# A change to a kernel

A Trainium2 kernel in raw Bass. Each change is traced through the code before it is run; then its result is given, and at the end why.

## The inputs

From the reference program:

~~~python
D_MODEL = 1024
BATCH = 1
SEQ = 512
DEPTH = 1
MEM_LEN = 256
ROPE_THETA = 10000.0
EPS = 1e-6
Q_BLOCK = 128
DSA_HEADS = 8
DSA_HEAD_DIM = 64
IDX_HEADS = 8
IDX_DIM = 64
TOPK_MAX = 256
MLA_HEADS = 8
MLA_NOPE = 64
MLA_ROPE = 32
MLA_QK = MLA_NOPE + MLA_ROPE
MLA_V = 64
MLA_Q_RANK = 256
MLA_KV_RANK = 128
MEM_HEADS = 4
MEM_HEAD_DIM = 64
N_GROUPS = 4
EXPERTS_PER_GROUP = 4
N_EXPERTS = N_GROUPS * EXPERTS_PER_GROUP
TOPK_IN_GROUP = 2
D_EXPERT = 256
DSA_WIDTH = DSA_HEADS * DSA_HEAD_DIM
MLA_WIDTH = MLA_HEADS * MLA_V
IN_SIZES = (DSA_WIDTH, DSA_HEAD_DIM, DSA_HEAD_DIM, IDX_HEADS * IDX_DIM, IDX_DIM, IDX_HEADS,
            MLA_Q_RANK, MLA_KV_RANK, MLA_ROPE, D_MODEL, D_MODEL)
IN_OFFSETS = tuple(int(v) for v in np.cumsum(IN_SIZES)[:-1])
N_IN = int(sum(IN_SIZES))
DEPTH_2 = 2
HEAD_DIM = 64
ROPE_DIM = HEAD_DIM // 4
ROPE_THETA_2 = 500000.0
FOX_HEADS = D_MODEL // (2 * HEAD_DIM)
NSA_HEADS = D_MODEL // (2 * HEAD_DIM)
NSA_KV_GROUPS = 2
CMP_BLOCK = 32
def setup_inputs(seed=0):
    out = dict(first_inputs(seed))
    for name, value in second_inputs(seed + 1).items():
        if name != "x":
            out[name + "_2"] = value
    return out
def setup_inputs(seed=0):
    import zlib
    import numpy as np
    out = dict(_drawn_inputs(seed))
    spreads = {}
    factors = {'dsa_q_norm_g': 8.0,
     'dsa_k_norm_g': 5.503,
     'mla_cq_norm_g': 7.129,
     'mla_ckv_norm_g': 7.236,
     'mla_q_norm_g': 8.0,
     'mla_k_norm_g': 7.876,
     'mem_x_norm_g': 5.473,
     'mem_q_norm_g': 7.843,
     'mem_k_norm_g': 8.0,
     'ev_cmp_pos_k_2': 200.0,
     'ev_cmp_pos_v_2': 78.064,
     'od_lambda_2': 8.0,
     'od_subln_g_2': 200.0,
     'moe_norm_g': 7.529,
     'moe_expert_bias': 8.0,
     'sandwich_g_2': 3.141,
     'mem_norm_g_2': 20.501}
    for name, (base, spread) in spreads.items():
        noise = np.random.default_rng([zlib.crc32(name.encode()), seed]).standard_normal(out[name].shape)
        drawn = base * np.exp(spread * noise) if base else spread * noise
        out[name] = __import__('jax').numpy.asarray(drawn.astype(out[name].dtype))
    for name, factor in factors.items():
        out[name] = (out[name] * factor).astype(out[name].dtype)
    return out
~~~

## The kernel

This version passes the check below. Parts that the changes do not touch are left out, as marked.

~~~python
import math
from collections import deque
from contextlib import ExitStack
import numpy as np
import concourse.bass as bass
import concourse.mybir as mybir
from concourse.alu_op_type import AluOpType as ALU
F32 = mybir.dt.float32
F32R = mybir.dt.float32r
I32 = mybir.dt.int32
ACT = mybir.ActivationFunctionType
AX = mybir.AxisListType.X
T = 512
NQ = 4
# ... lines 15 to 18 left out
LOWEST = -3e38
LAM_INIT = 0.8 - 0.6 * math.exp(-0.3)
NCMP = 31
# ... lines 22 to 25 left out
NBLK = 7
# ... lines 27 to 39 left out
def spread_cols(a, b):
    return tuple(h + k for h in range(a, b, 64) for k in SPREAD)
# ... lines 42 to 94 left out
    ident = np.eye(128, dtype=np.float32)
# ... lines 96 to 159 left out
        slots, before = rotation_of([HALVES_X if self.routed[m] else HALVES for m in halves])
        self.half = dict(zip(halves, slots))
        self.before = {m: None if b is None else halves[b] for m, b in zip(halves, before)}
# ... lines 163 to 174 left out
    users, slots, before = {}, [], []
# ... lines 176 to 188 left out
    def done(self, *key):
        if not key:
            self.steps += 1
            key = ("step", self.name, self.steps)
        name = f"{key[0]}_{self.name}"
        self.count[name] = self.count.get(name, 0) + 1
        self.plan.at[key] = (name, self.count[name])
        self.last = key
        return self.plan.sem(name), 1
# ... lines 198 to 205 left out
    def wait_ge(self, *key):
        key = key or self.last
        if key not in self.plan.at:
            assert self.plan.dry, key
            return
        name, value = self.plan.at[key]
        if value > self.seen.get(name, 0):
            self.seen[name] = value
            self.e.wait_ge(self.plan.sem(name), value)
    def take(self, pool, *key):
        i, after = self.pools[pool].popleft()
        for k in after:
            self.wait_ge(*k)
        self.plan.slot[key] = i
        return i
    def give(self, pool, key, *after):
        self.pools[pool].append((self.plan.slot[key], after))
    def set_apart(self, pool, other, n):
        self.pools[other] = deque(self.pools[pool].popleft() for _ in range(n))
    def put_back(self, pool, other):
        self.pools[pool].extend(self.pools.pop(other))
# ... lines 227 to 236 left out
class Kernel:
    def __init__(self, nc, ctx, dram):
        self.nc, self.dram = nc, dram
        self.plan = Plan(nc, ctx)
        def sb(name, shape, dt=F32):
            return ctx.enter_context(nc.sbuf_tensor(name, shape, dt))
# ... lines 243 to 256 left out
        with ExitStack() as own:
            def ob(name, shape, dt=F32):
                return own.enter_context(nc.sbuf_tensor(name, shape, dt))
# ... lines 260 to 270 left out
        self.S = sb("Sb", [128, 2, NQ, T])
        self.PT = sb("PT", [128, NQ, T])
        self.PTf = self.PT[:, :, :].rearrange("p a b -> p (a b)")
        self.O = sb("O", [128, NQ, T])
        self.sel = sb("sel", [128, 3, T])
        self.tab = sb("tab", [128, 4, T])
        self.ta = sb("ta", [128, NTA, T])
        self.td = sb("td", [128, NTD, T])
        self.small = sb("small", [128, NSMALL])
        self.const = sb("const", [128, NCONST])
        self.R = sb("R", [128, T])
# ... lines 282 to 285 left out
        self.banks = [ctx.enter_context(nc.psum_tensor(f"ps{i}", [128, T], F32))[:, :] for i in range(8)]
        self.ACC = self.banks[NBANK]
        self.ident, self.ones, self.blk = self.cs("ident"), self.cs("ones"), self.cs("blk")
# ... lines 289 to 302 left out
    def bank(self, *key):
        return self.banks[self.plan.slot.get(key, 0)]
    def tan(self, *key):
        return self.ta[:, self.plan.slot.get(key, 0), :]
    def tdn(self, *key):
        return self.td[:, self.plan.slot.get(key, 0), :]
# ... lines 309 to 312 left out
    def h(self, st):
        return [(self.hh[:, k, :], self.hl[:, k, :], [("hi", st, k), ("lo", st, k)]) for k in range(DC)]
# ... lines 315 to 343 left out
def ahead(K, me, key=None):
    if key in K.plan.tile or key is None:
        split_to(K, me, K.plan.reach[K.plan.tile[key] if key else 0])
# ... lines 347 to 380 left out
    end = b + 1
# ... lines 382 to 388 left out
def linear(K, me, key, name, layer, columns, src, m=128, n=T, row0=0, after=None, pool="ps"):
    bank = K.banks[me.take(pool, *key)]
# ... lines 391 to 393 left out
        last, end = k == len(src) - 1, padded(K, b) and not K.plan.dry
# ... lines 395 to 418 left out
def linear_group(K, me, specs, src, norm=None):
    banks = [K.banks[me.take("ps", *key)] for key, *_ in specs]
    for k, (hi, lo, ready) in enumerate(src):
        first, last = k == 0, k == len(src) - 1
# ... lines 423 to 427 left out
        for bank, (key, name, layer, columns, m) in zip(banks, specs):
# ... lines 429 to 440 left out
        for bank, (b, end), (key, name, layer, columns, m) in zip(banks, blocks, specs):
# ... lines 442 to 451 left out
def column_sums(K, me, acc, sq, key, first, last, rows=128, ncol=T, nh=1):
# ... lines 453 to 462 left out
def spread_root(K, me, key, s, inv, after, rows=128, ncol=T, nh=1):
    bank = K.banks[me.take("ps", *key)]
# ... lines 465 to 511 left out
def last_squares_pe(K, me, st):
    if paced(st):
        me.wait_ge("root", K.norm_before[st])
        me.wait_ge("sqa", st, DC - 2)
        column_sums(K, me, K.ACC, K.tan("sq", st, 0), ("ssk", st, DC - 2), True, False)
    else:
        me.wait_ge("sq", st, DC - 2)
        column_sums(K, me, K.ACC, K.tan("sq", st, DC - 2), ("ssk", st, DC - 2), False, False)
    me.wait_ge("sq", st, DC - 1)
    column_sums(K, me, K.ACC, K.tan("sq", st, DC - 1), ("ss", st), False, True)
def root_act(K, me, st, acc, summed, width, ncol=T, nh=1):
# ... lines 523 to 525 left out
    me.e.activation(s, summed_columns(acc, ncol, nh), ACT.Sqrt, bias=K.eps, scale=1.0 / width).then_inc(*me.done("root", st))
    me.give("sa", ("stat", st), ("bc", st))
def root_dve(K, me, st, ncol=T, nh=1):
# ... lines 529 to 547 left out
def norm_spread_pe(K, me, st):
    spread_root(K, me, ("bc", st), K.rt[:, :], ("inv", st), [("R", st)])
def norm_act(K, me, st):
    i = me.take("sa", "stat", st)
    me.wait_ge("ss", st)
    me.e.activation(K.stat[:, i, 0:NQ], summed_columns(K.ACC), ACT.Sqrt, bias=K.eps, scale=1.0 / D).then_inc(*me.done("root", st))
    me.give("sa", ("stat", st), ("inv", st))
def norm_dve(K, me, st):
    norm_root_dve(K, me, st)
    norm_spread_dve(K, me, st)
# ... lines 558 to 565 left out
def hi_act(K, me, key, hi, src, *ready):
    for r in ready:
        me.wait_ge(*r)
    me.e.activation(hi, src, ACT.Copy).then_inc(*me.done("hi", *key))
def lo_of(K, me, key, hi, lo, src):
    me.wait_ge("hi", *key)
    me.e.tensor_tensor(lo, src, hi.bitcast(F32), ALU.subtract).then_inc(*me.done("lo", *key))
def rotate_pe(K, me, st, n, xn, rows, rmat):
    bank = K.banks[me.take("ps", "rot", st, n)]
# ... lines 575 to 585 left out
def swap_act(K, me, st, n):
    i = me.take("ta", "swap", st, n)
    me.wait_ge("xh", st, n)
    for r in range(0, 128, 32):
        at = r + 32 if r % 64 == 0 else r - 32
        me.e.activation(K.ta[r:r + 32, i, :], K.tdn("xh", st, n)[at:at + 32, :], ACT.Copy).then_inc(*me.done("swap", st, n))
    me.give("ta", ("swap", st, n), ("tok", st, n))
def swap_dve(K, me, st, n, tb):
    swapped = K.tan("swap", st, n)
    me.wait_ge("swap", st, n)
    me.wait_ge("tab", tb)
    me.e.tensor_tensor(swapped, swapped, K.tab[:, tb % 4 + 1, :], ALU.mult).then_inc(*me.done("u", st, n))
def swap_pool(K, me, st, n, dst, tb, war):
    me.wait_ge("xh", st, n)
    me.wait_ge("tab", tb)
    for k in war:
        me.wait_ge(*k)
    me.e.tensor_tensor(dst, K.tdn("xh", st, n), K.tab[:, tb % 4, :], ALU.mult).then_inc(*me.done("cosine", st, n))
    me.wait_ge("u", st, n)
    me.wait_ge("cosine", st, n)
    me.e.tensor_tensor(dst, dst, K.tan("swap", st, n), ALU.add).then_inc(*me.done("tok", st, n))
def item(cols_, dst, rows=128, norm=None, rope=None, m=128, **kw):
    return dict(cols=cols_, dst=dst, rows=rows, norm=norm, rope=rope, m=m, **kw)
def heads_pe(K, me, st, weight, src, items, norm, group, done=False, values=None):
# ... lines 610 to 622 left out
        it = items[n]
# ... lines 624 to 649 left out
def heads_act(K, me, st, items, norm, group, done=False):
    n_ = len(items)
    if group > 1 and not done:
        ahead(K, me, ("L", st, group - 1))
        norm_act(K, me, norm)
    for step in range(n_ + 3):
        if step < n_:
            ahead(K, me, ("L", st, step))
        n = step - 3
        if 0 <= n < n_ and items[n]["rope"] is not None:
            swap_act(K, me, st, n)
        n = step - 1
        if 0 <= n < n_ and items[n]["norm"]:
            rows = items[n]["rows"]
            i = me.take("ta", "sq", st, n)
            me.wait_ge("L", st, n)
            me.e.activation(K.ta[0:rows, i, :], K.bank("L", st, n)[0:rows, :], ACT.Square).then_inc(*me.done("sq", st, n))
            me.give("ta", ("sq", st, n), ("ss", (st, n)))
        n = step - 2
        if 0 <= n < n_ and items[n]["norm"]:
            scaled_root_act(K, me, (st, n), items[n]["norm"][0], items[n].get("late"))
            if "late" in items[n]:
                continue
            i = me.take("ta", "rk", st, n)
            me.wait_ge("bc", (st, n))
            me.e.activation(K.ta[:, i, :], K.bank("bc", (st, n)), ACT.Copy).then_inc(*me.done("rk", st, n))
            me.give("ta", ("rk", st, n), ("xh", st, n))
def scaled_var_dve(K, me, st, acc, norm, width, nh=1):
# ... lines 678 to 688 left out
def scaled_root_act(K, me, st, nh=1, late=None):
# ... lines 690 to 698 left out
def heads_dve(K, me, st, items, norm, group, done=False, values=None):
# ... lines 700 to 733 left out
                me.e.tensor_tensor(dst, src[0:rows, :], K.R[0:rows, :], ALU.mult).then_inc(*me.done("xh", st, n))
# ... lines 735 to 743 left out
def heads_pool(K, me, st, items):
    n_ = len(items)
    for step in range(n_ + 3):
        if step < n_:
            ahead(K, me, ("L", st, step))
        n = step - 3
        if 0 <= n < n_ and items[n]["rope"] is not None:
            it = items[n]
            swap_pool(K, me, st, n, it["dst"], it["rope"], it.get("war", ()))
def values_turn_pe(K, me, st, items, n, ntile, pool="ps"):
    m = items[n]["m"]
    bank = K.banks[me.take(pool, "turn", st, n)]
    me.wait_ge("vc", st, n)
    for i in range(ntile):
        tp = me.e.transpose(bank[:, m * i:m * i + m], K.tan("vc", st, n)[0:m, 128 * i:128 * i + 128], K.ident[0:m, 0:m])
    tp.then_inc(*me.done("turn", st, n))
    me.give(pool, ("turn", st, n), ("val", st, n))
def values_pe(K, me, st, items, ntile=NQ, ticks=0):
# ... lines 762 to 765 left out
            linear(K, me, ("L", st, step), it["weight"], it.get("layer", 0), it["cols"], it["src"], it["m"], 128 * ntile,
                   after=[("vc", st, step)])
# ... lines 768 to 771 left out
def values_copy_act(K, me, st, items, n, ntile):
    m = items[n]["m"]
    i = me.take("ta", "vc", st, n)
    me.wait_ge("L", st, n)
    me.e.activation(K.ta[0:m, i, 0:128 * ntile], K.bank("L", st, n)[0:m, 0:128 * ntile], ACT.Copy).then_inc(
        *me.done("vc", st, n))
    me.give("ta", ("vc", st, n), ("turn", st, n))
def values_act(K, me, st, items, ntile=NQ, ticks=0):
# ... lines 780 to 787 left out
def values_out_dve(K, me, st, items, n, ntile, norm=None):
    m = items[n]["m"]
    dst, src = items[n]["dst"], by_tile(K.bank("turn", st, n)[:, 0:m * ntile], ntile)
    me.wait_ge("turn", st, n)
    for k in items[n].get("war", ()):
        me.wait_ge(*k)
    if norm:
        me.wait_ge("inv", norm)
        me.e.tensor_tensor(dst, src, bc(K.rt[:, :], m), ALU.mult).then_inc(*me.done("val", st, n))
    else:
        me.e.tensor_copy(dst, src).then_inc(*me.done("val", st, n))
def values_dve(K, me, st, items, ntile=NQ, ticks=0, norm=None):
# ... lines 800 to 807 left out
def values_pool(K, me, st, items, ticks=0):
# ... lines 809 to 873 left out
    it = pair[0]
# ... lines 875 to 890 left out
        for pk, pack in enumerate(packs(it)):
# ... lines 892 to 902 left out
    it = pair[0]
    bank = K.ACC
# ... lines 905 to 911 left out
        pk, c0 = pack_of(it, j)
# ... lines 913 to 918 left out
    bank = K.banks[me.take("ps", "rb", a, p)]
# ... lines 920 to 930 left out
def attention_pool(K, me, a, items, ticks=0):
# ... lines 932 to 937 left out
    for pk, w in enumerate(pack_sizes(it)):
# ... lines 939 to 946 left out
                me.e.tensor_copy(dst, src).then_inc(*me.done("PT", a, p, h, pk))
# ... lines 948 to 964 left out
                me.e.tensor_tensor_reduce(probs(K, a, p, h, i)[:, 0:w], bank[:, c], it["mask"](i), 1.0, LOWEST, ALU.add, ALU.max,
                                          mx).then_inc(*me.done("max", a, p, h, i))
# ... lines 967 to 975 left out
    me.e.tensor_scalar(batch_of(s[:, 8:16], it, b), batch_of(s[:, 0:8], it, b), -it["scale"], 1e28, ALU.mult,
                       ALU.min).then_inc(*me.done("nm", a, p, b))
# ... lines 978 to 1013 left out
def pt_free(a, p, first):
    return [("pv", a, p - 1)] if p >= 1 else list(first)
def attention_pe(K, me, a, items, ticks=0):
# ... lines 1017 to 1031 left out
def attention_act(K, me, a, items, first=(), pt_first=(), ticks=0):
# ... lines 1033 to 1046 left out
def attention_dve(K, me, a, items, first=(), pt_first=(), ticks=0):
# ... lines 1048 to 1088 left out
    K.o_last[c] = key
def causal(q, k, scale, v, tok, v_tok, c, mask=None, add=False, extra=None, **kw):
# ... lines 1091 to 1118 left out
def angle_table(K, me, tb, j, pos, scratch, free, war=()):
# ... lines 1120 to 1151 left out
            me.e.tensor_scalar(r, r, 3.1415925, -3.1415925, ALU.min, ALU.max).then_inc(*me.done("turns", tb, odd))
# ... lines 1153 to 1175 left out
        me.e.tensor_scalar(acc, acc, -2e38, NEG, ALU.is_ge, ALU.mult).then_inc(*me.done("mask", i))
# ... lines 1177 to 1188 left out
def head_sums(K, me, acc, sq, key, column, ones, first=False, last=False, rows=slice(0, 128)):
# ... lines 1190 to 1194 left out
    bank = K.banks[me.take("ps", "bc", "mlak", n)]
# ... lines 1196 to 1204 left out
    bank = K.banks[me.take("ps", "rot", "mlar", 0)]
# ... lines 1206 to 1240 left out
def square_of(K, me, key, src, summed, rows=slice(0, 128)):
# ... lines 1242 to 1388 left out
def mixer_pe(K, me):
# ... lines 1390 to 1394 left out
    for i in range(NQ):
        tp = me.e.transpose(bank[:, 8 * i:8 * i + 8], K.area[0:8, 19, 128 * i:128 * i + 128], K.ident[0:8, 0:8])
# ... lines 1397 to 1429 left out
    for m in range(2 * DC):
        n, g = divmod(m, 2)
        linear(K, me, ("gate", m), "w_in", 0, cols((A_GD, A_GM)[g] + 128 * n, (A_GD, A_GM)[g] + 128 * n + 128), h,
               after=[("scaled_gate", m)])
        linear(K, me, ("branch", m), ("w_branch_dsa", "w_branch_mla")[g], 0, cols(128 * n, 128 * n + 128), (oa, ob)[g],
               after=[("gated", m)])
# ... lines 1436 to 1502 left out
def mixer_dve(K, me):
# ... lines 1504 to 1556 left out
    free = [("end", "pe", "dsa")] + [(h, "oa", 1) for h in ("hi", "lo")]
# ... lines 1558 to 1734 left out
def add_normed_pe(K, me, v, side):
# ... lines 1736 to 1738 left out
    if side:
        mem_key_pe(K, me, side, 1)
        for n, it in enumerate(K.mem_values(side)):
            linear(K, me, ("L", ("mv", side), n), it["weight"], it["layer"], it["cols"], it["src"], it["m"], 256,
                   after=[("vc", ("mv", side), n)])
# ... lines 1744 to 1880 left out
def mem_key_pe(K, me, s, c):
    m = K.mem[s]
    linear(K, me, ("mk", s, c), m["wk"], m["layer"], cols(128 * c, 128 * c + 128), K.memory_halves(s), n=256,
           after=[("kT", s, c)])
# ... lines 1885 to 2002 left out
def route_turn_pe(K, me):
    bank = K.banks[me.take("ps", "route", "turn")]
    me.wait_ge("route", "across")
    for i in range(NQ):
        tp = me.e.transpose(bank[:, 20 * i:20 * i + 20], K.tan("across")[0:20, 128 * i:128 * i + 128], K.ident[0:20, 0:20])
# ... lines 2008 to 2038 left out
def router_act(K, me):
    me.wait_ge("end", "pe", ("matt", "mem0"))
    me.e.activation(K.wr[:, 0, :], K.sm("w_router", 0, 160), ACT.Copy).then_inc(*me.done("route", "wrh"))
    me.e.activation(K.identr[:, :], K.ident, ACT.Copy).then_inc(*me.done("route", "identr"))
# ... lines 2043 to 2174 left out
def moe_pe(K, me):
# ... lines 2176 to 2185 left out
    def bank(i):
        return K.bank("moe", i)
# ... lines 2188 to 2202 left out
    def turn_block(b):
        for half in range(2):
# ... lines 2205 to 2207 left out
            for c in range(4):
                k = 4 * half + c
                tp = me.e.transpose(bank(5 + half)[:, 128 * c:128 * c + 128], K.Xb[:, b % 2, 128 * k:128 * k + 128], K.ident)
            tp.then_inc(*me.done("xturn", b, half))
# ... lines 2212 to 2228 left out
    def turn_act(n):
# ... lines 2230 to 2233 left out
        for c in range(2):
            o = 256 * (n % 2) + 128 * c
            tp = me.e.transpose(bank(2)[:, o:o + 128], K.acts[:, n % 2, 128 * c:128 * c + 128], K.ident)
        tp.then_inc(*me.done("aturn", n))
# ... lines 2238 to 2266 left out
    free = [("act", end - 1), ("act", end), ("tlo", end), ("yrow", NBLK - 1, 0), ("yrow", NBLK - 1, 1), ("placed",),
# ... lines 2268 to 2292 left out
def moe_act(K, me):
    route_act(K, me)
    for i in range(NQ):
        for half in range(2):
            me.wait_ge("tokens", i, half)
            me.wait_ge("inv", "n2")
            me.e.activation(K.row[i][:, 512 * half:512 * half + 512], K.bank("tokens", i, half), ACT.Copy,
                            scale=K.rt[:, i:i + 1]).then_inc(*me.done("row", i, half))
# ... lines 2301 to 2367 left out
def y_row(K, me, b, half):
# ... lines 2369 to 2371 left out
    dst, src = K.y_rows[b % 2][:, 512 * half:512 * half + 512], K.bank("moe", 3 + half)
    me.wait_ge("sorted", NQ - 1)
    if me.name == "act":
        me.e.activation(dst, src, ACT.Copy).then_inc(*me.done("yrow", b, half))
    else:
        me.e.tensor_copy(dst, src).then_inc(*me.done("yrow", b, half))
# ... lines 2378 to 2467 left out
def gated_act(K, me, st, part, units, war, norm):
# ... lines 2469 to 2472 left out
    for step in range(n_ + 1):
# ... lines 2474 to 2477 left out
        if 0 <= n < n_:
# ... lines 2479 to 2481 left out
            me.e.activation(K.ta[:, i, :], K.tdn("scaled", *key), ACT.Silu).then_inc(*me.done("silu", *key))
            me.give("ta", ("silu", *key), ("hi", *key), ("lo", *key))
            hi_act(K, me, key, K.act[:, at + n, :], K.ta[:, i, :], ("prod", *key), ("gained", *key), *war)
def gated_dve(K, me, st, part, units, norm):
# ... lines 2486 to 2489 left out
    for step in range(n_ + 1):
# ... lines 2491 to 2494 left out
        if 0 <= n < n_:
# ... lines 2496 to 2498 left out
            me.wait_ge("R", norm)
            me.e.tensor_tensor(K.td[:, i, :], K.bank("gl", *key), K.R[:, :], ALU.mult).then_inc(*me.done("scaled", *key))
# ... lines 2501 to 2506 left out
            me.e.tensor_tensor(u, u, K.R[:, :], ALU.mult).then_inc(*me.done("gained", *key))
def gated_pool(K, me, st, part, units, war):
    n_, at = len(units), 16 * (part % 2)
    for step in range(n_ + 1):
# ... lines 2511 to 2515 left out
        if 0 <= n < n_:
# ... lines 2517 to 2519 left out
            me.wait_ge("gained", *key)
# ... lines 2521 to 2595 left out
def even_tables(K):
# ... lines 2597 to 2604 left out
    K.i_fv = [dict(weight="ev_w_in_2", cols=cols(E_FV + 128 * c, E_FV + 128 * c + 128), src=K.h("n3"), m=128,
                   dst=fv[:, :, 128 * c:128 * c + 128], war=war) for c in range(4)]
# ... lines 2607 to 2637 left out
def forget_gates(K, me):
    if me.name == "dve":
        me.wait_ge("tok", "fqk", 0)
        me.wait_ge("end", "pe", "moe")
        me.e.tensor_scalar(K.z, K.area[:, 12, :], K.sm("f_bias"), None, ALU.add).then_inc(*me.done("forget", "fz"))
    if me.name == "act":
# ... lines 2644 to 2646 left out
        me.e.activation(K.az, K.az, ACT.Exp, scale=-1.0).then_inc(*me.done())
        me.wait_ge()
        me.e.activation(K.az, K.az, ACT.Ln, bias=1.0).then_inc(*me.done("forget", "softplus"))
# ... lines 2650 to 2664 left out
    if me.name == "pe":
        bank = K.banks[me.take("ps", "forget", "gates")]
        me.wait_ge("forget", "bgate")
        for i in range(NQ):
            tp = me.e.transpose(bank[:, 24 * i:24 * i + 24], K.az[32:56, 128 * i:128 * i + 128], K.ident[32:56, 32:56])
        tp.then_inc(*me.done("forget", "gatest"))
# ... lines 2671 to 2678 left out
def compressed_side(K, me):
    e, a = me.e, K.area
    for s, at, tok, pos_ in ((0, 4, ("tok", "nsa", 4), "pos_k"), (1, 5, ("tok", "nsa", 5), "pos_v")):
        for half in range(2):
            if me.name == "dve":
                X = block_half(K, s, half)
                me.wait_ge(*tok)
                me.wait_ge("zeroed", s, half)
                for g in range(2):
                    rows = slice(64 * g, 64 * g + 64)
                    src = a[rows, at, :].rearrange("p (n l) -> p n l", l=16)[:, half:half + NCMP, :]
                    dst = X[rows, NCMP * 16 * g:NCMP * 16 * (g + 1)].rearrange("p (n l) -> p n l", l=16)
# ... lines 2691 to 2694 left out
    for s in range(2):
# ... lines 2696 to 2698 left out
        for l0 in range(0, 32, 8):
# ... lines 2700 to 2730 left out
            if me.name == "act" and l0 == 24:
                me.wait_ge("cmp", "gelu", s)
                e.activation(u, u, ACT.Tanh, scale=math.sqrt(2 / math.pi)).then_inc(*me.done("cmp", "tanh", s))
# ... lines 2734 to 2742 left out
        if me.name == "pe":
            bank = K.banks[me.take("ps", "hidt", s)]
            me.wait_ge("cmp", "hact", s)
            e.transpose(bank[:, 0:2 * NCMP], hs, K.ident[0:2 * NCMP, 0:2 * NCMP]).then_inc(*me.done("hidt", s))
# ... lines 2747 to 2772 left out
    for half in range(2):
        P = a[:, 18 + half, 0:W]
        P3 = P.rearrange("p (a k) -> p a k", k=NCMP)
        if me.name == "pe":
# ... lines 2777 to 2779 left out
            for m in range(4):
                me.wait_ge("tok", "nsa", m)
# ... lines 2782 to 2801 left out
        if me.name == "act":
            me.wait_ge("cmp", "d", half)
            e.activation(P, P, ACT.Exp, scale=64 ** -0.5).then_inc(*me.done("cmp", "e", half))
# ... lines 2805 to 2825 left out
    for half in range(2):
        for m in range(4):
            if me.name == "pe":
                bank = K.banks[me.take("ps", "cmp", "t", half, m)]
                me.wait_ge("cmp", "n", half)
                for i in range(NQ):
                    o = NCMP * (4 * m + i)
                    tp = e.transpose(bank[0:NCMP, 128 * i:128 * i + 128], a[:, 18 + half, o:o + NCMP], K.ident)
                tp.then_inc(*me.done("cmp", "t", half, m))
# ... lines 2835 to 2855 left out
def even_pe(K, me):
    h = K.h("n3")
    heads_pe(K, me, "fqk", "ev_w_in_2", h, K.i_fqk, "n3", 3)
# ... lines 2859 to 2862 left out
    heads_pe(K, me, "nsa", "ev_w_in_2", h, K.i_nsa, "n3", 0)
# ... lines 2864 to 2870 left out
def even_act(K, me):
    heads_act(K, me, "fqk", K.i_fqk, "n3", 3)
# ... lines 2873 to 2875 left out
    first = [("end", "pe", "moe"), ("tab", 4), ("forget", "cr"), ("forget", "gatest")]
    attention_act(K, me, "fox", K.i_fox, first, first)
    heads_act(K, me, "nsa", K.i_nsa, "n3", 0)
# ... lines 2879 to 2885 left out
def even_out(K, me):
    war = [("end", "pe", "nsa"), ("end", "dve", "nsa")]
    parts_of(K, me, "of", 4, 0, lambda c: K.area[:, 20 + c, :], [("whole", "of", c) for c in range(4)], war)
    parts_of(K, me, "on", 4, 8, lambda c: K.O[:, c, :], [("cmp", "add", c) for c in range(4)], war)
def even_dve(K, me):
    heads_dve(K, me, "fqk", K.i_fqk, "n3", 3)
# ... lines 2892 to 2894 left out
    first = [("end", "pe", "moe"), ("tab", 4), ("forget", "cr"), ("forget", "gatest")]
    attention_dve(K, me, "fox", K.i_fox, first, first)
    whole_out(K, me, "of", 20, [("out", "fox", c) for c in range(4)], [("pv", "fox", 3)])
    heads_dve(K, me, "nsa", K.i_nsa, "n3", 0)
# ... lines 2899 to 2907 left out
def even_pool(K, me):
    heads_pool(K, me, "fqk", K.i_fqk)
    values_pool(K, me, "fv", K.i_fv)
    for p in range(4):
        me.wait_ge("forget", "cr")
        if p >= 2:
            for h in range(2):
                me.wait_ge("S", "fox", p - 2, h, 1)
# ... lines 2916 to 2924 left out
    heads_pool(K, me, "nsa", K.i_nsa)
# ... lines 2926 to 2936 left out
    mem_load(K, me, "mem1")
    sandwich_pool(K, me, "x4", ("x", "x3"), "n4", "mem1")
# ... lines 2939 to 2958 stand in the diff
    for k in it["tok"]:
        me.wait_ge(*k)
    for i, part in score_order(it):
        g, c = score_at(it, i, part)
        (l, r), = it["mats"][part](i)
        if (i, part) == (1, 1):
            me.wait_ge("S", "diff", n, 0, 1)
        mm = me.e.matmul(K.bank("S", "diff", n, part, g)[:, c], l, r, start=True, stop=True)
        if i == groups(it)[g][-1]:
            mm.then_inc(*me.done("S", "diff", n, part, g))
# ... lines 2969 to 2982 stand in the diff
    for pk, w in enumerate(pack_sizes(it)):
        if me.name == ("dve" if pk % 2 else "act"):
            me.wait_ge("T", "diff", n, pk)
            for k in free:
                me.wait_ge(*k)
            if me.name == "act":
                me.e.activation(K.PTf[:, at:at + w], K.bank("T", "diff", n, pk)[:, 0:w], ACT.Copy).then_inc(
                    *me.done("PT", "diff", n, pk))
            else:
                me.e.tensor_copy(K.PTf[:, at:at + w], K.bank("T", "diff", n, pk)[:, 0:w]).then_inc(*me.done("PT", "diff", n, pk))
        at += w
# ... lines 2994 to 2996 left out
def diff_max_dve(K, me, n, it, S, free, part=0):
    if part == 0:
        me.take("sd", "sd", "diff", n)
    mx, nm, _, _ = part_stats(K, n, part)
    for i in range(NQ):
        w = it["width"](i)
        g, c = score_at(it, i, part)
        bank = K.bank("S", "diff", n, part, g)
        me.wait_ge("S", "diff", n, *score_ready(it, part, g))
        if it["mask"]:
            for k in free:
# ... lines 3008 to 3014 stand in the diff
    me.wait_ge()
    me.e.tensor_scalar(nm, mx, -it["scale"], 1e28, ALU.mult, ALU.min).then_inc(*me.done("nm", "diff", n, part))
def diff_exp_act(K, me, n, it, S, free, part=0):
    _, nm, total, _ = part_stats(K, n, part)
# ... lines 3019 to 3029 stand in the diff
    for part in range(2):
        me.wait_ge("exp", "diff", n, part, NQ - 1)
    me.e.tensor_scalar(s[:, 16:24], s[:, 8:16], 1e-30, None, ALU.max).then_inc(*me.done())
    me.wait_ge()
    me.e.reciprocal(s[:, 16:24], s[:, 16:24]).then_inc(*me.done("inverse", "diff", n))
def first_free(n):
# ... lines 3036 to 3042 stand in the diff
        me.wait_ge("scaled", m - 1)
    me.wait_ge("val", "vd", m)
    for i in range(NQ):
        for j in range(i + 1):
            c = place(it, j, i)
            me.wait_ge("PT", "diff", m, pack_of(it, j)[0])
            mm = me.e.matmul(K.ACC[:, 128 * i:128 * i + 128], K.PTf[:, c:c + 128], it["v"](j), start=j == 0, stop=j == i)
# ... lines 3050 to 3084 stand in the diff
    i = me.take("ta", "diffn", "dsq", m)
    ss = K.st_d("sd", "diff", m)[:, 0:4]
    me.wait_ge("pv", "diff", m)
    for q in range(NQ):
        c = slice(128 * q, 128 * q + 128)
# ... lines 3090 to 3114 stand in the diff
    e = me.e
    lb = [K.sm("lambda", 64 * j, 64) for j in range(4)]
    junk = K.mis[:, 64:128]
# ... lines 3118 to 3126 left out
def diff_combine_dve(K, me, n):
    total, r2 = part_stats(K, n, 0)[2], part_stats(K, n, 1)[3]
    diff_sums_dve(K, me, n)
    me.wait_ge("lambda", "lam")
    me.wait_ge()
    me.e.scalar_tensor_tensor(r2, r2, K.lam, total, ALU.mult, ALU.mult).then_inc(*me.done())
    me.wait_ge()
# ... lines 3134 to 3140 stand in the diff
    me.wait_ge("diffn", "droot", m)
    me.e.tensor_tensor(by_tile(K.tan("diffn", "dsq", m), NQ), by_tile(K.ACC, NQ), bc(s0[:, 0:4], 128), ALU.mult).then_inc(
        *me.done("scaled", m))
    me.give("sd", ("sd", "diff", m), ("scaled", m))
def diff_gained_dve(K, me, m):
    i = me.take("td", "gained", m)
# ... lines 3147 to 3172 stand in the diff
def diff_root_pool(K, me, m):
    e, s0 = me.e, K.st_d("sd", "diff", m)
    ss, r1 = s0[:, 0:4], s0[:, 16:20]
    me.wait_ge("diffn", "dsq", m)
    me.wait_ge("inverse", "diff", m)
    e.tensor_tensor(ss, ss, r1, ALU.mult).then_inc(*me.done())
    me.wait_ge()
    e.tensor_tensor(ss, ss, r1, ALU.mult).then_inc(*me.done())
    me.wait_ge()
    e.tensor_scalar(ss, ss, 1.0 / 128, EPS, ALU.mult, ALU.add).then_inc(*me.done())
    me.wait_ge()
    e.tensor_tensor(ss, ss, K.cs("root").broadcast_to([128, NQ]), ALU.pow).then_inc(*me.done())
# ... lines 3185 to 3200 stand in the diff
    oa = [(h, "oa", c) for h in ("hi", "lo") for c in range(4)]
    K.mg_war = [("end", "pe", "dsa")] + [(h, "ob", c) for h in ("hi", "lo") for c in range(4)]
    after = {s: [("x", v, k) for k in range(DC)] for s, v in (("mem1", "x4"), ("mem2", "x7"))}
    K.s_free = {"mem0": [("ss", "n1")], "mem1": [("ss", "n4")], "mem2": [("ss", "n7")]}
    K.p_free = dict(after, mem0=[("end", "pe", "dsa"), ("tab", 4)])
    K.o_free = dict(after, mem0=oa + [("tab", 4)])
    K.act_ffn = [[("ss", "n5")], [("ss", "n8")]]
    K.y_ffn = [[("x", v, k) for k in range(DC)] for v in ("x5", "x8")]
    K.group_after = {"x4": ("L", ("mq", "mem1"), 0), "x7": ("L", ("mq", "mem2"), 0), "x3": ("L", "fqk", 0), "x5": ("gl", ("ffn", 0), 0, 0), ("ffn", 0): ("L", "dqk", 0), "x8": ("gl", ("ffn", 1), 0, 0)}
    K.next_norm = {("ffn", 0): "n6", ("ffn", 1): None}
    K.before = {("ffn", 0): ("x", "x5"), ("ffn", 1): ("x", "x8")}
    K.o_last = [None] * 4
    order = ["n0", "n1", "n2", "n3", ("y", "x4"), "n4", ("y", "x5"), "n5", ("y", ("ffn", 0)), "n6", ("y", "x7"), "n7",
             ("y", "x8"), "n8", ("y", ("ffn", 1))]
    gains = dict(n0=("g_attn", 0), n1=("g_memx", 0), n2=("g_moe", 0), n3=("sand", 0), n4=("sand", 16), n5=("sand", 32),
                 n6=("sand", 48), n7=("sand", 64), n8=("sand", 80))
    K.gain = lambda st, k: K.sm(gains[st][0], gains[st][1] + k)
    K.y_last = lambda v, n: ("yk", v, 2, n) if v[0] == "ffn" else ("y", v, n)
    K.ticks = {"qa": 3}
    short = [K.S[:, n // 4, n % 4, 256:512] for n in range(8)]
    K.second = {"mla_att": None, "dsa": [K.area[:, 6 + n, :] for n in range(8)], "nsa": [K.S_h[:, n, :] for n in range(8)],
                "fox": [K.area[:, 17 + n, :] for n in range(7)] + [K.sel[:, 2, :]]}
# ... lines 3223 to 3287 left out
def sp_program(K, me):
# ... lines 3289 to 3296 left out
    me.e.dma_start(K.O[:, 0, :].bitcast(I32), d["d_pos"][:, 0, :]).then_inc(*me.landing("pos", "pos", 0))
# ... lines 3298 to 3300 left out
    for n in range(DC):
        me.wait_ge("x", ("ffn", 1), n)
# ... lines 3303 to 3325 left out
def pack(plan, a):
# ... lines 3327 to 3329 left out
    for n, (_, key) in enumerate(plan):
# ... lines 3331 to 3333 left out
        dst = out[n // 8, :, n % 8, :]
# ... lines 3335 to 3392 left out
~~~

## The check

Each version is built for the chip and then run in the instruction-level simulator with its race detector on. The run must end, and the outputs must be finite and agree with the reference within bounds. A version can fail by a data race, a semaphore race, a deadlock, NaN or inf, wrong values, a read of memory that it has not written, or a refusal by the build. The simulator fills memory that was never written with NaN and refuses most reads of bytes that still belong to an earlier tile.

## Change 1, to the kernel above

~~~diff
--- before.py
+++ after.py
@@ -2939,20 +2939,21 @@
 def diff_tables(K):
     a = K.area
     war = [("end", "pe", (("ffn", 0), 2))]
-    K.i_dqk = [item(spread_cols(128 * c, 128 * c + 128), a[:, c, :], rope=4, war=war) for c in range(16)]
+    K.i_dqk = [item(spread_cols(128 * c, 128 * c + 128), a[:, c, :], rope=4, war=war) for n in range(8) for c in (n, 8 + n)]
     vd = a[:, 16:24, :].rearrange("p a b -> p (a b)").rearrange("p (i m) -> p i m", i=NQ)
     K.i_vd = [dict(weight="od_w_in_2", cols=cols(2048 + 128 * c, 2048 + 128 * c + 128), src=K.h("n6"), m=128,
                    dst=vd[:, :, 128 * c:128 * c + 128], war=war) for c in range(8)]
     K.i_diff = []
     for n in range(8):
         it = dict(width=lambda i: 128 * (i + 1), mask=K.tri, scale=64 ** -0.5, nkey=NQ, causal=True,
-                  tok=[("tok", "dqk", n), ("tok", "dqk", 8 + n)], v=lambda j, n=n: vd[:, j, 128 * n:128 * n + 128],
+                  tok=[("tok", "dqk", 2 * n), ("tok", "dqk", 2 * n + 1)], v=lambda j, n=n: vd[:, j, 128 * n:128 * n + 128],
                   v_tok=[("val", "vd", n)])
         it["mats"] = [lambda i, n=n, r=r: [(a[r, n, 128 * i:128 * i + 128], a[r, 8 + n, 0:128 * (i + 1)])]
                       for r in (slice(0, 64), slice(64, 128))]
         K.i_diff.append(it)
-    K.first = [K.S[:, 0, :, :], K.O[:, :, :]]
-    K.other = [K.S[:, 1, :, :], K.tab[:, :, :]]
+    K.first = [[K.S[:, 0, i, :] for i in range(NQ)], [K.O[:, i, :] for i in range(NQ)]]
+    K.other = [[K.S[:, 1, i, :] for i in range(NQ)],
+               [K.sel[:, 1, 384:512], K.sel[:, 2, 0:256], K.sel[:, 1, 0:384], K.sel[:, 0, :]]]
     K.lam, K.gs = K.mis[:, 2:3], K.mis[:, 3:4]
 def diff_products_pe(K, me, n, it):
     score_banks(K, me, it, ("diff", n))
@@ -2969,14 +2970,14 @@
     score_banks_back(me, it, ("diff", n), "max")
 def diff_turn_pe(K, me, n, it, S, normed):
     for pk, pack in enumerate(packs(it)):
-        bank = K.banks[me.take("turns", "T", "diff", n, pk)]
+        bank = K.banks[me.take("ps", "T", "diff", n, pk)]
         me.wait_ge(*normed)
         for j, i0, c0 in pack:
             for i in range(i0, NQ):
                 c = c0 + 128 * (i - i0)
-                tp = me.e.transpose(bank[:, c:c + 128], S[:, i, 128 * j:128 * j + 128], K.ident)
+                tp = me.e.transpose(bank[:, c:c + 128], S[i][:, 128 * j:128 * j + 128], K.ident)
         tp.then_inc(*me.done("T", "diff", n, pk))
-        me.give("turns", ("T", "diff", n, pk), ("PT", "diff", n, pk))
+        me.give("ps", ("T", "diff", n, pk), ("PT", "diff", n, pk))
     me.alias("turned", "diff", n)
 def diff_turned_copy(K, me, n, it, free):
     at = 0
@@ -3008,7 +3009,7 @@
                 me.wait_ge(*k)
             for k in it.get("mask_tok", ()):
                 me.wait_ge(*k)
-            me.e.tensor_tensor_reduce(S[:, i, 0:w], bank[:, c], it["mask"](i), 1.0, LOWEST, ALU.add, ALU.max,
+            me.e.tensor_tensor_reduce(S[i][:, 0:w], bank[:, c], it["mask"](i), 1.0, LOWEST, ALU.add, ALU.max,
                                       mx[:, i:i + 1]).then_inc(*me.done("max", "diff", n, part, i))
         else:
             me.e.tensor_reduce(mx[:, i:i + 1], bank[:, c], AX, ALU.max).then_inc(*me.done("max", "diff", n, part, i))
@@ -3019,11 +3020,11 @@
     for i in range(NQ):
         w = it["width"](i)
         g, c = score_at(it, i, part)
-        src = S[:, i, 0:w] if it["mask"] else K.bank("S", "diff", n, part, g)[:, c]
+        src = S[i][:, 0:w] if it["mask"] else K.bank("S", "diff", n, part, g)[:, c]
         me.wait_ge("nm", "diff", n, part)
         for k in free:
             me.wait_ge(*k)
-        me.e.activation(S[:, i, 0:w], src, ACT.Exp, bias=nm[:, i:i + 1], scale=it["scale"],
+        me.e.activation(S[i][:, 0:w], src, ACT.Exp, bias=nm[:, i:i + 1], scale=it["scale"],
                         accum_out=total[:, i:i + 1]).then_inc(*me.done("exp", "diff", n, part, i))
 def diff_sums_dve(K, me, n):
     s = K.st_d("sd", "diff", n)
@@ -3036,7 +3037,7 @@
     ends = [("end", "pe", (("ffn", 0), 2)), ("end", "dve", "ffn0"), ("end", "pool", "ffn0")]
     return [("turned", "diff", n - 2)] if n >= 2 else ends
 def second_free(n):
-    return [("comb2", n - 2)] if n >= 2 else [("end", "pe", (("ffn", 0), 2)), ("tok", "dqk", 15)]
+    return [("comb2", n - 2)] if n >= 2 else [("end", "pe", (("ffn", 0), 2))]
 def diff_values_pe(K, me, m):
     it = K.i_diff[m]
     if m:
@@ -3050,35 +3051,45 @@
     mm.then_inc(*me.done("pv", "diff", m))
 def diff_value_pe(K, me, n):
     it = K.i_vd[n]
-    linear(K, me, ("L", "vd", n), it["weight"], 0, it["cols"], it["src"], after=[("vc", "vd", n)], pool="turns")
+    linear(K, me, ("L", "vd", n), it["weight"], 0, it["cols"], it["src"], after=[("vc", "vd", n)])
 def diff_features_pe(K, me, m):
-    bank = K.banks[me.take("turns", "feat", m)]
+    bank = K.banks[me.take("ps", "feat", m)]
     me.wait_ge("scaled", m)
     for i in range(NQ):
         tp = me.e.transpose(bank[:, 128 * i:128 * i + 128], K.tan("diffn", "dsq", m)[:, 128 * i:128 * i + 128], K.ident)
     tp.then_inc(*me.done("feat", m))
-    me.give("turns", ("feat", m), ("gained", m))
+    me.give("ps", ("feat", m), ("gained", m))
+def diff_tile_pe(K, me, t):
+    linear(K, me, ("L", "dqk", t), "od_w_in_2", 0, K.i_dqk[t]["cols"], K.h("n6"), after=[("xh", "dqk", t)])
+def diff_output_pe(K, me, m):
+    diff_turn_pe(K, me, m, K.i_diff[m], K.first[m % 2], ("comb2", m))
+    values_turn_pe(K, me, "vd", K.i_vd, m, NQ)
+    if m:
+        diff_features_pe(K, me, m - 1)
+    diff_values_pe(K, me, m)
 def diff_pe(K, me):
-    h = K.h("n6")
-    heads_pe(K, me, "dqk", "od_w_in_2", h, K.i_dqk, "n6", 3)
-    me.set_apart("ps", "turns", 2)
-    diff_products_pe(K, me, 0, K.i_diff[0])
+    linear_group(K, me, [(("L", "dqk", t), "od_w_in_2", 0, K.i_dqk[t]["cols"], 128) for t in range(3)], K.h("n6"), "n6")
+    for t in range(3):
+        me.give("ps", ("L", "dqk", t), ("xh", "dqk", t))
+    last_squares_pe(K, me, "n6")
+    diff_tile_pe(K, me, 3)
+    norm_spread_pe(K, me, "n6")
     diff_value_pe(K, me, 0)
-    for n in range(10):
-        if n + 1 < 8:
-            diff_products_pe(K, me, n + 1, K.i_diff[n + 1])
-        if 1 <= n < 9:
-            diff_turn_pe(K, me, n - 1, K.i_diff[n - 1], K.first[(n - 1) % 2], ("comb2", n - 1))
-        if n < 8:
-            values_turn_pe(K, me, "vd", K.i_vd, n, NQ, pool="turns")
-        if 1 <= n < 9:
-            diff_values_pe(K, me, n - 1)
-        if n >= 2:
-            diff_features_pe(K, me, n - 2)
-        if n + 1 < 8:
-            diff_value_pe(K, me, n + 1)
-    me.put_back("ps", "turns")
+    for n in range(8):
+        diff_products_pe(K, me, n, K.i_diff[n])
+        if 1 <= n < 7:
+            diff_tile_pe(K, me, 2 * n + 3)
+        if n == 7:
+            diff_value_pe(K, me, n)
+        if n:
+            diff_output_pe(K, me, n - 1)
+        if 1 <= n < 7:
+            diff_value_pe(K, me, n)
+        if n < 6:
+            diff_tile_pe(K, me, 2 * n + 4)
     me.alias("hfree", "n7")
+    diff_output_pe(K, me, 7)
+    diff_features_pe(K, me, 7)
     me.alias("end", "pe", "diff")
     sandwich_pe(K, me, "x7", "od_w_out_2", 0, K.parts(0, 8, 8, "dt"), "mem2")
 def diff_squares_act(K, me, m):
@@ -3090,25 +3101,46 @@
         me.e.activation(K.ta[:, i, c], K.ACC[:, c], ACT.Square, accum_out=ss[:, q:q + 1]).then_inc(
             *me.done("diffn", "dsq", m) if q == NQ - 1 else me.done())
     me.give("ta", ("diffn", "dsq", m), ("feat", m))
+def diff_hi_act(K, me, m):
+    hi_act(K, me, ("dt", m), K.act[:, m, :], K.tdn("gained", m), ("gained", m), ("S", "diff", m, 1, 2))
 def diff_act(K, me):
-    heads_act(K, me, "dqk", K.i_dqk, "n6", 3)
+    def exps(n, part):
+        S, free = ((K.first, first_free), (K.other, second_free))[part]
+        diff_exp_act(K, me, n, K.i_diff[n], S[n % 2], free(n), part)
+    ahead(K, me, ("L", "dqk", 2))
+    norm_act(K, me, "n6")
+    ahead(K, me, ("L", "dqk", 3))
     ahead(K, me, ("L", "vd", 0))
     me.wait_ge("lambda", "lsum")
     me.e.activation(K.mis[:, 4:6], K.mis[:, 0:2], ACT.Exp).then_inc(*me.done("lambda", "lexp"))
-    for n in range(11):
-        if 2 <= n < 10:
-            diff_squares_act(K, me, n - 2)
+    for t in range(3):
+        swap_act(K, me, "dqk", t)
+    ahead(K, me, ("L", "dqk", 4))
+    exps(0, 0)
+    swap_act(K, me, "dqk", 3)
+    values_copy_act(K, me, "vd", K.i_vd, 0, NQ)
+    exps(0, 1)
+    for n in range(1, 10):
+        if n < 7:
+            ahead(K, me, ("L", "dqk", 2 * n + 3))
+            swap_act(K, me, "dqk", 2 * n + 2)
         if n < 8:
-            diff_exp_act(K, me, n, K.i_diff[n], K.first[n % 2], first_free(n), 0)
+            exps(n, 0)
+            ahead(K, me, ("L", "vd", n))
+        if n < 9:
+            diff_turned_copy(K, me, n - 1, K.i_diff[n - 1], pt_free("diff", n - 1, first_free(0)))
+        if n < 8:
+            exps(n, 1)
+        if n >= 2:
+            diff_hi_act(K, me, n - 2)
+        if n < 9:
+            diff_squares_act(K, me, n - 1)
+        if n < 7:
+            swap_act(K, me, "dqk", 2 * n + 3)
+        if n < 6:
+            ahead(K, me, ("L", "dqk", 2 * n + 4))
+        if n < 8:
             values_copy_act(K, me, "vd", K.i_vd, n, NQ)
-            if n + 1 < 8:
-                ahead(K, me, ("L", "vd", n + 1))
-            diff_exp_act(K, me, n, K.i_diff[n], K.other[n % 2], second_free(n), 1)
-        if 1 <= n < 9:
-            diff_turned_copy(K, me, n - 1, K.i_diff[n - 1], pt_free("diff", n - 1, first_free(0)))
-        if n >= 3:
-            m = n - 3
-            hi_act(K, me, ("dt", m), K.act[:, m, :], K.tdn("gained", m), ("gained", m), ("S", "diff", m, 1, 2))
     me.alias("end", "act", "diff")
     sandwich_act(K, me, "x7", "n7", "mem2")
 def diff_lambda_dve(K, me):
@@ -3134,7 +3166,7 @@
     P1, P2 = K.first[n % 2], K.other[n % 2]
     for i in range(NQ):
         w = 128 * (i + 1)
-        me.e.scalar_tensor_tensor(P1[:, i, 0:w], P2[:, i, 0:w], r2[:, i:i + 1], P1[:, i, 0:w], ALU.mult, ALU.add).then_inc(
+        me.e.scalar_tensor_tensor(P1[i][:, 0:w], P2[i][:, 0:w], r2[:, i:i + 1], P1[i][:, 0:w], ALU.mult, ALU.add).then_inc(
             *me.done("comb2", n) if i == NQ - 1 else me.done())
 def diff_scaled_dve(K, me, m):
     s0 = K.st_d("sd", "diff", m)
@@ -3147,26 +3179,60 @@
     me.wait_ge("feat", m)
     me.e.tensor_scalar(K.td[:, i, :], K.bank("feat", m), K.gs, None, ALU.mult).then_inc(*me.done("gained", m))
     me.give("td", ("gained", m), ("lo", "dt", m))
+def diff_scaled_by_norm_dve(K, me, t):
+    i = me.take("td", "xh", "dqk", t)
+    me.wait_ge("L", "dqk", t)
+    me.wait_ge("R", "n6")
+    me.e.tensor_tensor(K.td[:, i, :], K.bank("L", "dqk", t), K.R[:, :], ALU.mult).then_inc(*me.done("xh", "dqk", t))
+    me.give("td", ("xh", "dqk", t), ("cosine", "dqk", t), ("swap", "dqk", t))
 def diff_dve(K, me):
-    heads_dve(K, me, "dqk", K.i_dqk, "n6", 3)
+    def maxima(n, part):
+        S, free = ((K.first, first_free), (K.other, second_free))[part]
+        diff_max_dve(K, me, n, K.i_diff[n], S[n % 2], free(n), part)
+    ahead(K, me, ("L", "dqk", 2))
+    norm_dve(K, me, "n6")
+    ahead(K, me, ("L", "dqk", 3))
     ahead(K, me, ("L", "vd", 0))
     diff_lambda_dve(K, me)
-    for n in range(11):
+    diff_scaled_by_norm_dve(K, me, 0)
+    diff_scaled_by_norm_dve(K, me, 1)
+    swap_dve(K, me, "dqk", 0, 4)
+    diff_scaled_by_norm_dve(K, me, 2)
+    swap_dve(K, me, "dqk", 1, 4)
+    ahead(K, me, ("L", "dqk", 4))
+    maxima(0, 0)
+    diff_scaled_by_norm_dve(K, me, 3)
+    swap_dve(K, me, "dqk", 2, 4)
+    maxima(0, 1)
+    swap_dve(K, me, "dqk", 3, 4)
+    diff_combine_dve(K, me, 0)
+    for n in range(1, 10):
+        if n < 7:
+            ahead(K, me, ("L", "dqk", 2 * n + 3))
+            diff_scaled_by_norm_dve(K, me, 2 * n + 2)
         if n < 8:
-            diff_max_dve(K, me, n, K.i_diff[n], K.first[n % 2], first_free(n), 0)
-            diff_max_dve(K, me, n, K.i_diff[n], K.other[n % 2], second_free(n), 1)
-        if 1 <= n < 9:
-            diff_combine_dve(K, me, n - 1)
-        if n >= 3:
-            diff_gained_dve(K, me, n - 3)
-        if 2 <= n < 10:
-            diff_scaled_dve(K, me, n - 2)
-        if n + 1 < 8:
-            ahead(K, me, ("L", "vd", n + 1))
-        if 1 <= n < 9:
+            maxima(n, 0)
+        if n < 7:
+            swap_dve(K, me, "dqk", 2 * n + 2, 4)
+        if n < 8:
+            maxima(n, 1)
+        if n < 7:
+            diff_scaled_by_norm_dve(K, me, 2 * n + 3)
+        if n < 8:
+            ahead(K, me, ("L", "vd", n))
+        if n < 9:
             diff_turned_copy(K, me, n - 1, K.i_diff[n - 1], pt_free("diff", n - 1, first_free(0)))
+            values_out_dve(K, me, "vd", K.i_vd, n - 1, NQ, "n6")
+        if n >= 2:
+            diff_gained_dve(K, me, n - 2)
         if n < 8:
-            values_out_dve(K, me, "vd", K.i_vd, n, NQ, "n6")
+            diff_combine_dve(K, me, n)
+        if n < 9:
+            diff_scaled_dve(K, me, n - 1)
+        if n < 7:
+            swap_dve(K, me, "dqk", 2 * n + 3, 4)
+        if n < 6:
+            ahead(K, me, ("L", "dqk", 2 * n + 4))
     me.alias("end", "dve", "diff")
     war = [("end", w, "diff") for w in ("pe", "act")]
     sandwich_dve(K, me, "x7", 56, ("x", ("ffn", 0)), "n7", war, "mem2")
@@ -3185,16 +3251,28 @@
     me.wait_ge()
     e.tensor_tensor(ss, ss, r1, ALU.mult).then_inc(*me.done("diffn", "droot", m))
 def diff_pool(K, me):
-    heads_pool(K, me, "dqk", K.i_dqk)
+    def turned_sum(t):
+        swap_pool(K, me, "dqk", t, K.i_dqk[t]["dst"], 4, K.i_dqk[t]["war"])
+    ahead(K, me, ("L", "dqk", 3))
     ahead(K, me, ("L", "vd", 0))
-    for n in range(11):
-        if 2 <= n < 10:
-            diff_root_pool(K, me, n - 2)
-        if n >= 3:
-            m = n - 3
-            lo_of(K, me, ("dt", m), K.act[:, m, :], K.act[:, 8 + m, :], K.tdn("gained", m))
-        if n + 1 < 8:
-            ahead(K, me, ("L", "vd", n + 1))
+    for t in range(3):
+        turned_sum(t)
+    ahead(K, me, ("L", "dqk", 4))
+    turned_sum(3)
+    for n in range(1, 10):
+        if n < 7:
+            ahead(K, me, ("L", "dqk", 2 * n + 3))
+            turned_sum(2 * n + 2)
+        if n < 8:
+            ahead(K, me, ("L", "vd", n))
+        if n >= 2:
+            lo_of(K, me, ("dt", n - 2), K.act[:, n - 2, :], K.act[:, 6 + n, :], K.tdn("gained", n - 2))
+        if n < 9:
+            diff_root_pool(K, me, n - 1)
+        if n < 7:
+            turned_sum(2 * n + 3)
+        if n < 6:
+            ahead(K, me, ("L", "dqk", 2 * n + 4))
     mem_load(K, me, "mem2")
     sandwich_pool(K, me, "x7", ("x", ("ffn", 0)), "n7", "mem2")
 def tables(K):
~~~

### Trace

1. Hunks in order.
   - `diff_tables`: `K.i_dqk` is reordered to (0,8,1,9,...). Each head's `tok` becomes keys 2n and 2n+1. `K.first` and `K.other` become lists of four tiles, and `K.other[1]` moves from `K.tab` to pieces of `K.sel`.
   - `diff_turn_pe`, `diff_value_pe`, `diff_features_pe`: PSUM pool "turns" becomes "ps".
   - max, exp and combine: `S[:, i, ...]` becomes `S[i][:, ...]`.
   - `second_free`: the wait on `tok dqk 15` goes.
   - `diff_pe`: `heads_pe`, `set_apart` and `put_back` go, and tiles, products and outputs are interleaved.
   - `diff_act`, `diff_dve`, `diff_pool`: rewritten to match, with new semaphore orders for `xh`, `swap`, `u`, `tok`.

2. Do the reordered keys name the right tiles? For t=0 the item has c=0; for t=1, c=8; for t=2, c=1; for t=15, c=15. Head n reads `a[r, n, ...]` and `a[r, 8 + n, ...]`, and waits `("tok","dqk",2n)` and `2n+1`, the keys of columns n and 8+n. Pool issues `turned_sum` for 0,1,2,3, then 2n+2 and 2n+3 for n=1..6, ending at 14 and 15. The counts rise in key order.

3. Do the new `K.other[1]` pieces hold the widths? The widths are 128, 256, 384 and 512. The pieces are `sel[:,1,384:512]` (128), `sel[:,2,0:256]` (256), `sel[:,1,0:384]` (384) and `sel[:,0,:]` (512). They are disjoint and each fits. `K.tab` is therefore free for the rotations throughout, which is why the `tok dqk 15` wait can go. Whether anything still reads `sel` after the ffn is in lines left out.

4. Are the `S[i]` operands legal? Each entry is a two-dimensional [128, w] slice over all partitions, fp32, in SBUF. The transpose reads `S[i][:, 128j:128j+128]` only for i >= j, inside the width 128(i+1). That holds.

5. The PSUM pool now has one deque for everything, so its size matters. `K.ACC = K.banks[NBANK]` with eight banks allows NBANK at most 7. The MoE code uses `bank(5 + half)`, thus index 6 of its banks, and `ACC` is separate. So "ps" has seven banks.

6. How many banks does `diff_products_pe` hold? One head has two parts of 128+256+384+512 = 1280 columns, 2560 in all. The Trainium skill, on the PSUM page, gives 512 fp32 columns per bank, so at least five banks are needed. Nothing in the loop takes or returns a bank between score matmuls: `score_banks` precedes the token waits and `score_banks_back` follows the loop. The line `if (i, part) == (1, 1): me.wait_ge("S", "diff", n, 0, 1)` fits a bank shared by the parts. The old code ran with 7 − 2 = 5 banks for products, so the number is exactly five.

7. The deque is now run by hand. `take` does `popleft` and at once waits for each key in `after`; `give` appends.
   - Start: b0..b6.
   - `linear_group` takes b0, b1, b2. The loop gives them back with `("xh","dqk",0)`, `1`, `2`. Deque: b3,b4,b5,b6,b0,b1,b2.
   - `diff_tile_pe(K, me, 3)` takes b3 with `after=[("xh", "dqk", t)]`, t=3. Deque: b4,b5,b6,b0,b1,b2,b3.
   - `norm_spread_pe` takes b4 and returns it on `R`.
   - `diff_value_pe(K, me, 0)` takes b5 and returns it on `vc vd 0`.
   - Deque: b6,b0,b1,b2,b3,b4,b5.
   - `diff_products_pe(K, me, 0, ...)` takes five: b6, b0 (xh 0), b1 (xh 1), b2 (xh 2), b3 (xh 3).
   
   The bodies that perform the gives in `linear` and `spread_root` are left out, but the printed `after` argument names the release key. The starting bank numbers do not matter, only the order of release.

8. Question: can `xh dqk 3` arrive before products 0 are issued? In `diff_dve` the order is scaled 0, scaled 1, swap 0, scaled 2, swap 1, `ahead(... 4)`, `maxima(0, 0)`, and only then `diff_scaled_by_norm_dve(K, me, 3)`. `maxima(0, 0)` calls `diff_max_dve`, which does `me.wait_ge("S", "diff", n, *score_ready(it, part, g))` for head 0. Those increments are attached to the score matmuls of products 0: `mm.then_inc(*me.done("S", "diff", n, part, g))`.
   So PE waits for the fourth `xh` increment of this stage before its first score matmul, and VectorE waits for a score matmul before the instruction that gives that increment. The Trainium skill, on the TensorE page, calls the VectorE queue strict FIFO; only TensorE pulls weight loads ahead, and its matmuls, which carry the `S` increments here, stay in program order. The circle is closed.

9. Could something release it? `xh` counts on `xh_dve`, and only VectorE's `diff_scaled_by_norm_dve` raises it in this stage, so key 3 has its own value, one above key 2. PE's `seen` cannot already hold that value. ACT and Pool do not help: ACT's `exps(0, 0)` waits for `nm`, which follows the maxima; Pool's `turned_sum(3)` waits for `xh 3`. If `score_banks` took more than five banks, b3 would still be among them.

10. Remaining places, briefly. In the steady loop VectorE issues scaled 2n+2 before `maxima(n, 0)`, and scaled 2n+3 after `maxima(n, 1)`; tile 2n+3 is issued by PE after products n, so those do not meet the same trap in this form. `diff_gained_dve(n-2)` waits `feat`, which PE makes in output n−1, after turn n−1 needs `comb2 n−1`, issued on VectorE in the prior trip. `diff_hi_act` waits `S diff m 1 2`, long past. `ahead` runs in one order on ACT, VectorE and Pool: 2, 3, vd0, 4, then 5, vd1, 6 and so on, matching PE.

11. Weighing. The addresses, tile widths and token keys stand up. The riskiest unseen matter is prior use of `sel`, but it comes behind the circle of steps 7 and 8, which depends on no timing. PE stands at the fifth bank of head 0 and VectorE at the first maximum. The forecast is a hang at the start of the diff attention.

Verdict before the run: it deadlocks (chance of passing: 7 in 100).

### Result

The version deadlocked.

~~~text
DeadlockException: Deadlock detected!
simulate(): machine quiescent with 5 timeline(s) still parked — deadlock:
  Core 0: DVE waits for PE, PE waits for DVE.
  Core 0: DVE is stuck at I-19354 (EventSemaphore, just before kernel.py:3012): s_S_pe (Sem109) is 136 and must be >= 137. PE I-8712 (Matmult, kernel.py:2967) would add 1, but comes 3 instructions after I-8709, where PE is stuck; 55 more instructions would add to it.
  Core 0: PE is stuck at I-8709 (EventSemaphore, just before kernel.py:2967): s_xh_dve (Sem167) is 38 and must be >= 39. DVE I-19363 (TensorTensor, kernel.py:3186) would add 1, but comes 10 instructions after I-19354, where DVE is stuck; 14 more instructions would add to it.
  Core 0: SP is stuck at I-23145 (EventSemaphore, just before kernel.py:342): s_wh_act (Sem129) is 332 and must be >= 333. ACT I-14824 (Activation, kernel.py:358) would add 1, but comes 15 instructions after I-14805, where ACT is stuck; 93 more instructions would add to it.
  Core 0: PL is stuck at I-21257 (EventSemaphore, just before kernel.py:606): s_u_dve (Sem168) is 22 and must be >= 23. DVE I-19365 (TensorTensor, kernel.py:597) would add 1, but comes 11 instructions after I-19354, where DVE is stuck; 13 more instructions would add to it.
  Core 0: ACT is stuck at I-14805 (EventSemaphore, just before kernel.py:3027): s_nm_dve (Sem179) is 48 and must be >= 49. DVE I-19361 (TensorScalarPtr, kernel.py:3017) would add 1, but comes 9 instructions after I-19354, where DVE is stuck; 19 more instructions would add to it.
~~~

## Trying a fix

Step 8 found it: PE at I-8709 needs `s_xh_dve` 39 for its fifth bank; DVE at I-19354 needs `s_S_pe` 137, while I-19363 gives `xh` 3. That scaling needs only tile 3 and `R`, so VectorE can issue it before `maxima(0, 0)`.

~~~diff
--- before.py
+++ after.py
@@ -3200,7 +3200,7 @@
     diff_scaled_by_norm_dve(K, me, 2)
     swap_dve(K, me, "dqk", 1, 4)
+    diff_scaled_by_norm_dve(K, me, 3)
     ahead(K, me, ("L", "dqk", 4))
     maxima(0, 0)
-    diff_scaled_by_norm_dve(K, me, 3)
     swap_dve(K, me, "dqk", 2, 4)
     maxima(0, 1)
~~~

`xh` 3 now follows work that needs no score, so PE can fill all five banks. A reused `td` slot waits at most for early swaps and cosines. Recounting seven banks, each later product takes banks released in earlier trips, and the final outputs find theirs too. The unseen risks are the `ta` slot count, the weight ring behind `ahead`, and earlier or constant data in `sel`; they leave some doubt. Chance of passing: 77 in 100.

The patched version passed the check.

The run confirms that moving the one call cures the fault, with tiles 4 to 15 still issued among the heads; the patched version was not run on a chip. "needs only tile 3 and `R`" is too narrow: the call also takes a `td` slot and waits for its release. "fifth bank" rests on the left-out `score_banks`. VectorE gives up starting the first maxima before tile 3 is scaled. Issuing tile 3 after the products of head 0 in `diff_pe`, with the `ahead` calls moved to match, is likely another cure; it was not run. The `sel` pieces passed along with the rest, not tested alone.

## Why change 1 failed

A bank's release key must be raised by an instruction that stands, on its own engine, before any wait for the work that takes the bank. The rule comes from the code's in-order waits. Before the change `heads_dve` finished all sixteen tiles ahead of the first maximum, and the values, the turns and the features took their banks from "turns", apart from the products. The Trainium skill's VectorE strict FIFO and its hang page's unsatisfiable waits make a chip hang likely too (not run).

The trace in hindsight. Steps 7 and 8 decided it: the deque order with the key `xh 3` among the banks of head 0, against `maxima(0, 0)` standing before the scaling of tile 3.

One slip, in step 10: "`ahead` runs in one order on ACT, VectorE and Pool: 2, 3, vd0, 4". Pool has no 2; `diff_pool` begins with `ahead(K, me, ("L", "dqk", 3))`. It does not touch the finding.

Steps 5 and 6 inferred seven banks and five per head, because the value of `NBANK` and the body of `score_banks` are left out; the wait for 39 shows that one of the banks taken carried the key `xh 3`, not that it was the fifth. The patched version leaves the `sel` pieces in place, so the step 3 doubt did not fail the check.

To carry over. When bank pools are merged and stages interleaved, follow the deque to the release key of each bank taken, and check that the instruction giving that key stands on its engine before any wait for the work that takes the bank, and that nothing it waits for on another engine needs that work either.
